# A change to a kernel

A Trainium2 kernel in raw Bass. Each change is traced through the code before it is run; then its result is given, and at the end why.

## The inputs

From the reference program:

~~~python
D_MODEL = 1024
BATCH = 1
SEQ = 128
DEPTH = 2
DEC_BATCH = 1
DEC_SEQ = 256
PAST_LEN = 128
GRID_W = 64
EPS = 1e-6
HEADS_A = 4
DK_A = 128
DV_A = 128
CONV_K = 5
CHUNK_A = 64
HEADS_B = 4
DK_B = 64
DV_B = 128
CHUNK_B = 64
HEADS_C = 8
KV_HEADS_C = 2
HEAD_DIM_C = 64
GROUP_C = HEADS_C // KV_HEADS_C
WINDOW = 128
Q_BLOCK = 128
ROPE_BASE = 10000.0
N_EXPERTS = 16
D_EXPERT = 512
EC_CAPACITY = 2
ADA_CHUNKS = 6
IN_SIZES = (
    HEADS_A * DK_A, HEADS_A * DK_A, HEADS_A * DV_A, HEADS_A * DV_A,
    HEADS_A, HEADS_A, HEADS_A, HEADS_A,
    HEADS_B * DK_B, HEADS_B * DK_B, HEADS_B * DV_B, HEADS_B * DV_B,
    HEADS_B, HEADS_B, HEADS_B, HEADS_B,
    HEADS_C * HEAD_DIM_C, KV_HEADS_C * HEAD_DIM_C, KV_HEADS_C * HEAD_DIM_C,
    D_MODEL, D_MODEL, D_MODEL,
)
N_IN = sum(IN_SIZES)
CONV_CH_A = 2 * HEADS_A * DK_A + HEADS_A * DV_A
kernel_name = "hybrid_diffusion_delta_mlstm_swa_ec_step"
~~~

The reference program's inputs, by name, type and shape:

~~~text
x_prompt: float32 [1, 128, 1024]
x_sample: float32 [1, 256, 1024]
cache_attn_k: float32 [1, 2, 128, 2, 64]
cache_attn_v: float32 [1, 2, 128, 2, 64]
state_delta: float32 [1, 2, 2, 4, 128, 128]
state_mlstm_c: float32 [1, 2, 2, 4, 64, 128]
state_mlstm_n: float32 [1, 2, 2, 4, 64]
state_mlstm_m: float32 [1, 2, 2, 4]
c: float32 [1, 1024]
c_ctx: float32 [1024]
ada_w: float32 [2, 1024, 6144]
ada_b: float32 [2, 6144]
norm1_g: float32 [2, 1024]
norm2_g: float32 [2, 1024]
w_in: float32 [2, 1024, 7456]
conv_qkv_a: float32 [2, 5, 1536]
delta_a_log: float32 [2, 2, 4]
delta_dt_bias: float32 [2, 2, 4]
delta_norm_g: float32 [2, 128]
mlstm_i_bias: float32 [2, 2, 4]
mlstm_f_bias: float32 [2, 2, 4]
mlstm_norm_g: float32 [2, 128]
attn_sink: float32 [2, 8]
w_branch_a: float32 [2, 512, 1024]
w_branch_b: float32 [2, 512, 1024]
w_branch_c: float32 [2, 512, 1024]
w_out: float32 [2, 1024, 1024]
w_router: float32 [2, 1024, 16]
w_expert_gate: float32 [2, 16, 1024, 512]
w_expert_up: float32 [2, 16, 1024, 512]
w_expert_down: float32 [2, 16, 512, 1024]
final_norm_g: float32 [1024]
~~~

## The kernel

This version passes the check below. Parts that the changes do not touch are left out, as marked.

~~~python
from contextlib import ExitStack
import concourse.bass as bass
from concourse import mybir
F32 = mybir.dt.float32
ALU = mybir.AluOpType
ACT = mybir.ActivationFunctionType
AX = mybir.AxisListType.X
D = 1024
KT = D // 128
SEQ, DSEQ, PAST = 128, 256, 128
N = SEQ + DSEQ
TILES = N // 128
GROUPS = ((0, 0, SEQ), (1, SEQ, N))
DEPTH = 2
EPS = 1e-6
H = 4
CH = 64
DKB, VA = 64, 132
CONV_K = 5
PADW = 2 + SEQ + 4 + DSEQ + 2
HC, DC = 8, 64
NE = 16
CAP_S, CAP_P = 2 * DSEQ // NE, 2 * SEQ // NE
ROWS = CAP_S + CAP_P
SLOT_E = 64
NEG = -1.0e30
ADA_BLOCKS = 6 * D // 512
C_QA, C_GATE_A, C_QB, C_VB, C_OB, C_GATE_B, C_QC, C_KC, C_G = 0, 2048, 2064, 2576, 3088, 3600, 3616, 4128, 4384
RING = 4
MIX_BLOCKS = 3 * 3 + 2
HEAD_BLOCKS = ADA_BLOCKS + 9
PLAIN_BLOCKS = HEAD_BLOCKS + MIX_BLOCKS
LAYER_BLOCKS = PLAIN_BLOCKS + 3 * NE
Q_BLOCK = ADA_BLOCKS + 7
def loads_in_slot(last):
    return sum(8 if i == Q_BLOCK else 1 for i in range(last % RING, last + 1, RING))
E_UNROLL = 4
assert PLAIN_BLOCKS % RING == 0 and (3 * E_UNROLL) % RING == 0
BATCHES = ((0, 0, 0), (0, 1, 0), (1, 0, 1), (2, 0, 1), (2, 1, 1), (1, 1, 1))
NB = len(BATCHES)
LEVELS = (1, 2, 4, 8, 16, 32)
class Track:
    def __init__(self, sem, steps, base):
        self.sem, self.steps, self.made, self.base = sem, list(steps), 0, base
        self.per = len(self.steps)
        self.number = {s: i + 1 for i, s in enumerate(self.steps)}
        assert len(self.number) == self.per
    def at(self, l, step):
        return l * self.per + self.base + self.number[step]
    def before(self, l):
        return l * self.per + self.base
    def mark(self, step):
        assert self.steps[self.made % self.per] == step, (self.steps[self.made % self.per], step)
        self.made += 1
        return self.sem
    def looped(self, turns, body):
        self.made += (turns - 1) * body
# ... lines 58 to 99 left out
    where, cols, at = {}, [], 0
# ... lines 101 to 105 left out
def build_step(nc, args):
# ... lines 107 to 111 left out
    ds = bass.ds
    with ExitStack() as ctx:
        def sb(name, words):
            return ctx.enter_context(nc.sbuf_tensor(name, [128, words], F32))
        def sem(name):
            return ctx.enter_context(nc.semaphore(name))
        PS = ctx.enter_context(nc.psum_tensor("PS", [128, 8, 512], F32))
# ... lines 119 to 122 left out
        mod_b = sb("mod", 48 * 2)
        vec_row = sb("vec_row", 128)
        vecT = sb("vecT", 128)
        condT = sb("condT", KT * 2)
        fin_g = sb("fin_g", KT)
        affine = sb("affine", 2 * KT * 2)
        rstd = sb("rstd", N)
        small = sb("small", 1728)
        arena = sb("arena", 22784)
        xT = xT_b[:, :].rearrange("p (k n) -> p k n", k=KT)
        hT = hT_b[:, :].rearrange("p (k n) -> p k n", k=KT)
        mod = mod_b[:, :].rearrange("p (c v) -> p c v", v=2)
        def K(name):
            a, n = where[name]
            return const[:, a:a + n]
        def carve(base, at, *shape):
            n = 1
            for s in shape:
                n *= s
            assert at + n <= base.shape[1], (at, n)
            v = base[:, at:at + n]
            if len(shape) == 2:
                v = v.rearrange("p (a b) -> p a b", a=shape[0])
            if len(shape) == 3:
                v = v.rearrange("p (a b c) -> p a b c", a=shape[0], b=shape[1])
            if len(shape) == 4:
                v = v.rearrange("p (a b c d) -> p a b c d", a=shape[0], b=shape[1], c=shape[2])
            return v
        class Place:
            def __init__(self, base, at=0):
                self.base, self.at = base, at
            def __call__(self, *shape):
                n = 1
                for s in shape:
                    n *= s
                v = carve(self.base, self.at, *shape)
                self.at += n
                return v
        def over(ap, axis, n):
            shape = list(ap.shape)
            shape.insert(axis, n)
            return ap.unsqueeze(axis).broadcast_to(shape)
        P = Place(small)
# ... lines 166 to 204 left out
        A = Place(arena)
        yT = [A(H, N) for _ in range(3)]
        phase0 = A.at
        A = Place(arena, phase0)
# ... lines 209 to 214 left out
        A = Place(arena, phase0 - 2 * H * N)
# ... lines 216 to 219 left out
        A = Place(arena, phase0)
# ... lines 221 to 231 left out
        A = Place(arena, phase0)
# ... lines 233 to 243 left out
        A = Place(arena, phase0)
# ... lines 245 to 248 left out
        A = Place(arena, 0)
        xsT = A(KT, NE, ROWS)
# ... lines 251 to 258 left out
        diag = carve(arena, 0, NE, 128)
        ye = carve(arena, e0, NE // 2, D)
        A = Place(arena, e0 + NE // 2 * D)
        silu_g = A(4, ROWS)
        hidT = A(2, 4, ROWS)
        x_tok = carve(arena, phase0, TILES, D)
        cond_rows = carve(arena, phase0 + TILES * D, 128)
        y_tok = x_tok
        rng = range
        steps = {
            "ring_used": [("block", i) for i in rng(LAYER_BLOCKS)],
            "pre_pe": ["rows", "x"], "pre_act": ["vec", "x"], "pre_dve": ["clear", "x"],
            "ada_pe": ["vec", "mod"], "ada_act": ["vec", "rate"], "ada_dve": ["mod"],
            "nrm_pe": ["ss0", "ss1"], "nrm_act": ["sq0", "sqrt0", "h0", "sq1", "sqrt1", "h1"],
            "nrm_dve": ["rstd0", "xn0", "rstd1", "xn1"],
            "gate_pe": ["proj", "cum"], "gate_act": ["exp", "ln", "ecum"], "gate_dve": ["biased", "lf", "args", "done"],
# ... lines 275 to 315 left out
            + [("sg", j) for j in rng(NE // 2)] + [("xs", k) for k in rng(KT)],
            "rt_pool": ["clear"],
            "cb_pe": [("x", k) for k in rng(KT)], "cb_dve": [("x", k) for k in rng(KT)],
            "ex_pe": [(e, s) for e in rng(NE) for s in ("g", "u", "d")],
            "ex_act": [(e, s) for e in rng(NE) for s in ("silu", "d")],
            "ex_dve": [(e, s) for e in rng(NE) for s in ("hid", "d")],
        }
        def base(name):
            return RING if name == "ring_used" else 7 if name.startswith("ex_") else 1
        T = {name: Track(sem(name), s, base(name)) for name, s in steps.items()}
# ... lines 326 to 335 left out
        apart = {e: sem(f"apart_{e}") for e in ("pe", "pool")}
        VEC_LOADS, STORES = 15, 13
        STATE_LOADS = 12
        def prime(eng, kind):
            for name in by_engine[kind]:
                eng.sem_inc(T[name].sem, base(name))
        def W(eng, l, name, step):
            eng.wait_ge(T[name].sem, T[name].at(l, step))
        def WE(eng, l, eg, name, step, back=0):
            t = T[name]
            per_expert = t.per // NE
            eng.wait_ge(t.sem, t.at(l, step) - back * per_expert + eg * (E_UNROLL * per_expert))
        block = ctx.enter_context(nc.Block())
        @block.sync
        def _(sp):
            def load_block(l, i, src, e=None):
                sp.wait_ge(T["ring_used"].sem, l * LAYER_BLOCKS + 1 + i + (0 if e is None else e * 3))
                kt = src.shape[1]
                dst = ring[:, (i % RING) * KT * 512:(i % RING + 1) * KT * 512].rearrange("p (k n) -> p k n", k=kt)
                sp.dma_start(dst[:, :, 0:src.shape[2]], src).then_inc(slot_in[i % RING], 16)
            def rows(w, l, c0, c1):
                return w[ds(l, 1), :, c0:c1].rearrange("a (k p) n -> p (a k) n", p=128)
            sp.dma_start(const[:, :], consts).then_inc(start_in, 16)
            sp.dma_start(x_tok[:, 0:1, :], x_prompt.rearrange("b (t p) d -> p (b t) d", p=128)).then_inc(start_in, 16)
            sp.dma_start(x_tok[:, 1:3, :], x_sample.rearrange("b (t p) d -> p (b t) d", p=128)).then_inc(start_in, 16)
            sp.dma_start(cond_rows[0:8, :], c_ctx.rearrange("(k p) -> k p", p=128)).then_inc(start_in, 16)
            sp.dma_start(cond_rows[8:16, :], c_lat.rearrange("b (k p) -> (b k) p", p=128)).then_inc(start_in, 16)
            sp.dma_start(cond_rows[16:24, :], final_g.rearrange("(k p) -> k p", p=128)).then_inc(start_in, 16)
            with sp.Fori(0, DEPTH) as l:
                i = 0
                for b in range(ADA_BLOCKS):
                    load_block(l, i, rows(ada_w, l, 512 * b, 512 * b + 512))
                    i += 1
                for c0, c1 in ((0, 512), (512, 1024), (1024, 1536), (1536, 2048), (C_QB, C_QB + 512),
                               (C_VB, C_VB + 512), (C_OB, C_OB + 512), (C_QC, C_QC + 512), (C_KC, C_KC + 256)):
                    if i == Q_BLOCK:
                        sp.wait_ge(T["ring_used"].sem, l * LAYER_BLOCKS + 1 + i)
                        dst = ring[:, (i % RING) * KT * 512:(i % RING + 1) * KT * 512]
                        dst = dst.rearrange("p (k j g c) -> p g j k c", k=KT, j=4, g=2)
                        for g in range(2):
                            for j in range(4):
                                o = c0 + 256 * g + 64 * j
                                sp.dma_start(dst[:, g, j], rows(w_in, l, o, o + 64)).then_inc(slot_in[i % RING], 16)
                    else:
                        load_block(l, i, rows(w_in, l, c0, c1))
                    i += 1
                for r, w in enumerate((w_a, w_b, w_c)):
                    load_block(l, i, rows(w, l, 0, D))
                    for h in range(2):
                        c0 = C_G + r * D + 512 * h
                        load_block(l, i + 1 + h, rows(w_in, l, c0, c0 + 512))
                    i += 3
                for h in range(2):
                    load_block(l, i, rows(w_out, l, 512 * h, 512 * h + 512))
                    i += 1
                with sp.Fori(0, NE // E_UNROLL) as eg:
                    for u in range(E_UNROLL):
                        for n, w in enumerate((w_gate, w_up, w_down)):
                            src = w[ds(l, 1), ds(eg * E_UNROLL + u, 1)].rearrange("a e (k p) n -> p (a e k) n", p=128)
                            load_block(l, i + 3 * u + n, src, eg * E_UNROLL)
            sp.wait_ge(final_act, 2)
            sp.dma_start(y_prompt.rearrange("b (t p) d -> p (b t) d", p=128), y_tok[:, 0:1, :]).then_inc(final_stored, 16)
            sp.dma_start(y_sample.rearrange("b (t p) d -> p (b t) d", p=128), y_tok[:, 1:3, :]).then_inc(final_stored, 16)
            sp.wait_ge(final_stored, 32)
            sp.wait_ge(stored, 16 * STORES * DEPTH)
        @block.gpsimd
        def _(pool):
            prime(pool, "pool")
            with pool.Fori(0, DEPTH) as l:
                count = [0, 0, 0]
                def load(dst, src, which=0, slow=False):
                    pool.sem_inc(apart["pool"], 1)
                    pool.dma_start(dst, src, allow_slow_non_contiguous=slow).then_inc((vec_in, state_in, stored)[which], 16)
                    count[which] += 1
                def bcast(dst, src):
                    load(dst, src.partition_broadcast(128) if len(src.shape) == 1 else src.broadcast_to([128] + list(src.shape[1:])))
# ... lines 412 to 452 left out
                load(new_m[:, ds(l, 1)].rearrange("b a d h -> (b a) d h"), m_state[0:1, 0], 2)
                pool.wait_ge(stored, 16 * 11 + l * (16 * STORES))
                W(pool, l, "ml_dve", ("y", 2))
                W(pool, l, "ml_act", ("yt", 2))
# ... lines 457 to 460 left out
                load(new_v[:, ds(l, 1)].rearrange("b a p h d -> p (b a h d)"), kv_tok[:, 0, 128:256], 2)
                pool.wait_ge(stored, 16 * 13 + l * (16 * STORES))
                W(pool, l, "rt_pe", ("xs", KT - 1))
                W(pool, l, "rt_pe", ("sg", NE // 2 - 1))
                pool.sem_inc(apart["pool"], 1)
                nc.gpsimd.memset(ye[32:64], 0.0)
                nc.gpsimd.memset(ye[96:128], 0.0).then_inc(T["rt_pool"].mark("clear"), 1)
                assert count == [VEC_LOADS, STATE_LOADS, STORES], count
        @block.tensor
        def _(pe):
            mm = nc.tensor.matmul
            ident, ones = K("ident"), K("ones")
            def tr(out, in_, n=128):
                return nc.tensor.transpose(out, in_, ident[0:n, 0:n])
            def block_view(i, kt=KT):
                return ring[:, (i % RING) * KT * 512:(i % RING + 1) * KT * 512].rearrange("p (k n) -> p k n", k=kt)
            def landed(l, i, e=None):
                whole = loads_in_slot(LAYER_BLOCKS - RING + i % RING)
                pe.wait_ge(slot_in[i % RING], l * (16 * whole) + 16 * loads_in_slot(i)
                           + (0 if e is None else e * (48 // RING)))
            def used(i):
                return T["ring_used"].mark(("block", i))
            def channels(i, c, out):
                w = block_view(i)
                for k in range(KT):
                    ins = mm(out, w[:, k, 128 * c:128 * c + 128], hT[:, k, :], start=k == 0, stop=k == KT - 1)
                return ins
            def tokens(i, t, out, c0=0, c1=512):
                w = block_view(i)
                for k in range(KT):
                    ins = mm(out, hT[:, k, 128 * t:128 * t + 128], w[:, k, c0:c1], start=k == 0, stop=k == KT - 1)
                return ins
            def column_sums(l, which):
                W(pe, l, "nrm_act", f"sq{which}")
                for k in range(KT):
                    ins = mm(PS[:, 5, 0:N], ones, norm_sq[:, k, :], start=k == 0, stop=k == KT - 1)
                ins.then_inc(T["nrm_pe"].mark(f"ss{which}"), 1)
            prime(pe, "pe")
            pe.wait_ge(start_in, 16 * 6)
            tr(PS[:, 7, 384:408], cond_rows[0:24, :], 24).then_inc(T["pre_pe"].mark("rows"), 1)
            pe.wait_ge(T["pre_act"].sem, T["pre_act"].at(0, "vec"))
            for k in range(KT):
                for t in range(TILES):
                    ins = tr(PS[:, k, 128 * t:128 * t + 128], x_tok[:, t, 128 * k:128 * k + 128])
            ins.then_inc(T["pre_pe"].mark("x"), 1)
            pe.wait_ge(T["pre_act"].sem, T["pre_act"].at(0, "x"))
            pe.wait_ge(T["pre_dve"].sem, T["pre_dve"].at(0, "x"))
            with pe.Fori(0, DEPTH) as l:
                blk = 0
                pe.wait_ge(vec_in, 16 * VEC_LOADS + l * (16 * VEC_LOADS))
                pe.wait_ge(T["cb_dve"].sem, T["cb_dve"].before(l))
                tr(PS[:, 6, 0:125], vec_row[0:125, :], 125).then_inc(T["ada_pe"].mark("vec"), 1)
                column_sums(l, 0)
                for b in range(ADA_BLOCKS):
                    landed(l, blk)
                    w = block_view(blk)
                    for c in range(4):
                        for k in range(KT):
                            o = 2 * (4 * b + c)
                            ins = mm(PS[:, 7, o:o + 2], w[:, k, 128 * c:128 * c + 128],
                                     condT[:, 2 * k:2 * k + 2], start=k == 0, stop=k == KT - 1)
                    ins.then_inc(used(blk), 1)
                    blk += 1
                pe.drain().then_inc(T["ada_pe"].mark("mod"), 1)
                W(pe, l, "nrm_act", "h0")
                for t in range(TILES):
                    for k in range(KT):
# ... lines 528 to 538 left out
                for j in range(12):
# ... lines 540 to 545 left out
                    if j % 4 == 3:
                        pe.drain().then_inc(used(blk), 1)
                        blk += 1
                W(pe, l, "gate_dve", "done")
                for j in range(8):
                    W(pe, l, "conv_act", ("sq", j))
                    mm(PS[:, j, 0:N], ones, (X if j % 2 else XT).rearrange("p h s -> p (h s)")[:, 0:N],
                       start=True, stop=True).then_inc(T["conv_pe"].mark(("ss", j)), 1)
                W(pe, l, "conv_dve", ("unit", 7))
                for b, (t, d, g) in enumerate(BATCHES):
# ... lines 556 to 594 left out
                    for c in range(2):
                        cc = c if d == 0 else 1 - c
                        ch = slice(CH * cc, CH * cc + CH)
                        S = states[:, g, d]
# ... lines 599 to 829 left out
                for k in range(KT):
# ... lines 831 to 835 left out
                    ins = mm(PS[:, 4 + k % 2, 0:NE * CAP_P], h_tok[:, 0, 128 * k:128 * k + 128], sel[:, 0, :, CAP_S:ROWS],
                             start=True, stop=True)
                    ins.then_inc(T["rt_pe"].mark(("xs", k)), 1)
                base_blk = blk
                with pe.Fori(0, NE // E_UNROLL) as eg:
                    W(pe, l, "rt_dve", ("xs", KT - 1))
                    for u in range(E_UNROLL):
                        for n, name in enumerate(("g", "u")):
                            landed(l, base_blk + 3 * u + n, eg * E_UNROLL)
                            w = block_view(base_blk + 3 * u + n)
                            if n == 0:
                                WE(pe, l, eg, "ex_dve", (u, "hid"), 2)
                            for f in range(4):
                                for k in range(KT):
                                    ins = mm(PS[:, 2 * (u % 2) + n, ROWS * f:ROWS * f + ROWS], w[:, k, 128 * f:128 * f + 128],
                                             xsT[:, k, ds(eg * E_UNROLL + u, 1), :].rearrange("p a r -> p (a r)"),
                                             start=k == 0, stop=k == KT - 1)
                            ins.then_inc(T["ex_pe"].mark((u, name)), 1)
                            pe.drain().then_inc(used(base_blk + 3 * u + n), 1)
                        landed(l, base_blk + 3 * u + 2, eg * E_UNROLL)
                        w = block_view(base_blk + 3 * u + 2, 4)
                        WE(pe, l, eg, "ex_dve", (u, "hid"))
                        WE(pe, l, eg, "ex_dve", (u, "d"), 2)
                        WE(pe, l, eg, "ex_act", (u, "d"), 2)
                        o = SLOT_E * (u % 2)
                        for n in range(2):
                            for f in range(4):
                                ins = mm(PS[o:o + ROWS, 4 + 2 * (u % 2) + n, :], hidT[:, u % 2, f, :], w[:, f, 512 * n:512 * n + 512],
                                         start=f == 0, stop=f == 3)
                        ins.then_inc(T["ex_pe"].mark((u, "d")), 1)
                        pe.drain().then_inc(used(base_blk + 3 * u + 2), 1)
                T["ring_used"].looped(NE // E_UNROLL, 3 * E_UNROLL)
                T["ex_pe"].looped(NE // E_UNROLL, 3 * E_UNROLL)
                W(pe, l, "ex_dve", (NE - 1, "d"))
                W(pe, l, "ex_act", (NE - 1, "d"))
                W(pe, l, "rt_pool", "clear")
# ... lines 872 to 889 left out
        def _(act):
            f = nc.scalar.activation
            flat = lambda v: v.rearrange("p h s -> p (h s)")
            def copy(out, in_):
                return f(out, in_, ACT.Copy)
            def norm(l, which, sh, a):
                if which == 0:
                    act.wait_ge(T["cb_dve"].sem, T["cb_dve"].before(l))
                else:
                    W(act, l, "mix_dve", ("x", KT - 1))
                    W(act, l, "mix_pe", ("o", KT - 1))
                f(norm_sq, xT, ACT.Square).then_inc(T["nrm_act"].mark(f"sq{which}"), 1)
                W(act, l, "nrm_pe", f"ss{which}")
                f(rstd[:, :], PS[:, 5, 0:N], ACT.Sqrt, bias=EPS, scale=1.0 / D).then_inc(T["nrm_act"].mark(f"sqrt{which}"), 1)
                W(act, l, "nrm_dve", f"xn{which}")
                W(act, l, "ada_dve", "mod")
                for k in range(KT):
                    for g, a0, a1 in GROUPS:
                        n = 2 * (KT * which + k) + g
                        ins = f(hT[:, k, a0:a1], hT[:, k, a0:a1], ACT.Identity, bias=mod[:, sh + k, g:g + 1],
                                scale=affine[:, n:n + 1])
                ins.then_inc(T["nrm_act"].mark(f"h{which}"), 1)
            prime(act, "act")
            act.wait_ge(T["pre_pe"].sem, T["pre_pe"].at(0, "rows"))
            f(condT[:, :].rearrange("p (k v) -> p v k", v=2), PS[:, 7, 384:400].rearrange("p (v k) -> p v k", v=2), ACT.Silu)
            copy(fin_g[:, :], PS[:, 7, 400:408]).then_inc(T["pre_act"].mark("vec"), 1)
            act.wait_ge(T["pre_pe"].sem, T["pre_pe"].at(0, "x"))
            copy(xT[:, 0:4, :], PS[:, 0:4, 0:N]).then_inc(T["pre_act"].mark("x"), 1)
            act.wait_ge(T["pre_dve"].sem, T["pre_dve"].at(0, "x"))
            act.drain()
            with act.Fori(0, DEPTH) as l:
                W(act, l, "ada_pe", "vec")
                copy(vecT[:, 0:125], PS[:, 6, 0:125]).then_inc(T["ada_act"].mark("vec"), 1)
                act.wait_ge(vec_in, 16 * VEC_LOADS + l * (16 * VEC_LOADS))
                f(neg_rate, a_log_b, ACT.Exp).then_inc(T["ada_act"].mark("rate"), 1)
                norm(l, 0, 0, 0)
                W(act, l, "gate_dve", "biased")
                f(gates[:, :, 0:8], gates[:, :, 0:8], ACT.Exp, scale=-1.0)
                f(soft, soft, ACT.Exp, scale=-1.0)
# ... lines 929 to 935 left out
                for j in range(13):
                    if j < 12:
# ... lines 938 to 940 left out
                        copy(pads[:, j % 4, 2:2 + SEQ], PS[:, j % 4, 0:SEQ])
                        copy(pads[:, j % 4, 6 + SEQ:6 + N], PS[:, j % 4, SEQ:N]).then_inc(T["conv_act"].mark(("pad", j)), 1)
                    if j:
                        W(act, l, "conv_dve", ("conv", j - 1))
                        f(qkvT[:, j - 1, 0:SEQ], acc[:, (j - 1) % 2, 0:SEQ], ACT.Silu)
                        f(qkvT[:, j - 1, SEQ:N], acc[:, (j - 1) % 2, SEQ + 4:N + 4], ACT.Silu)\
                            .then_inc(T["conv_act"].mark(("silu", j - 1)), 1)
                act.drain()
                for j in range(8):
                    if j >= 2:
                        W(act, l, "conv_pe", ("ss", j - 2))
                    f((X if j % 2 else XT).rearrange("p h s -> p (h s)")[:, 0:N], qkvT[:, j, :], ACT.Square)\
                        .then_inc(T["conv_act"].mark(("sq", j)), 1)
                for j in range(8):
                    W(act, l, "conv_pe", ("ss", j))
# ... lines 956 to 959 left out
                    s = 128.0 if j < 4 else 1.0
                    f(nrm[:, j % 2, 0:N], PS[:, j, 0:N], ACT.Sqrt, bias=EPS * s, scale=s).then_inc(T["conv_act"].mark(("root", j)), 1)
                for b in range(NB):
                    W(act, l, "delta_dve", ("d", b))
# ... lines 964 to 1033 left out
                for t in range(TILES):
                    for u in range(2):
                        W(act, l, "rt_pe", ("ht", t, u))
                        copy(h_tok[:, t, 512 * u:512 * u + 512], PS[:, 5 + u, :]).then_inc(T["rt_act"].mark(("ht", t, u)), 1)
                with act.Fori(0, NE // E_UNROLL) as eg:
                    W(act, l, "rt_pool", "clear")
                    for u in range(E_UNROLL):
                        WE(act, l, eg, "ex_pe", (u, "g"))
                        WE(act, l, eg, "ex_dve", (u, "hid"), 1)
                        f(silu_g.rearrange("p f r -> p (f r)"), PS[:, 2 * (u % 2), 0:4 * ROWS], ACT.Silu)\
                            .then_inc(T["ex_act"].mark((u, "silu")), 1)
                        WE(act, l, eg, "ex_pe", (u, "d"))
                        o = SLOT_E * (u % 2)
                        dst = ye[o:o + ROWS, ds(eg * (E_UNROLL // 2) + u // 2, 1), 0:512].rearrange("p a n -> p (a n)")
                        copy(dst, PS[o:o + ROWS, 4 + 2 * (u % 2), :]).then_inc(T["ex_act"].mark((u, "d")), 1)
                T["ex_act"].looped(NE // E_UNROLL, 2 * E_UNROLL)
            act.wait_ge(final_pe, 1)
            f(rstd[:, :], PS[:, 5, 0:N], ACT.Sqrt, bias=EPS, scale=1.0 / D).then_inc(final_act, 1)
            act.wait_ge(final_pe, 2)
# ... lines 1053 to 1057 left out
        def _(v):
            V = nc.vector
            TT, TS, STT, RED = V.tensor_tensor, V.tensor_scalar, V.scalar_tensor_tensor, V.tensor_reduce
            flat = lambda a: a.rearrange("p h s -> p (h s)")
            def heads(bank):
                return PS[:, bank, :].rearrange("p (h s) -> p h s", h=H)
            def norm(l, which):
                W(v, l, "nrm_act", f"sqrt{which}")
                V.reciprocal(rstd[:, :], rstd[:, :]).then_inc(T["nrm_dve"].mark(f"rstd{which}"), 1)
                v.drain()
                TT(hT, xT, over(rstd[:, :], 1, KT), ALU.mult).then_inc(T["nrm_dve"].mark(f"xn{which}"), 1)
            prime(v, "dve")
            V.memset(bias_b[:, 0:8], 0.0).then_inc(T["pre_dve"].mark("clear"), 1)
            v.wait_ge(T["pre_pe"].sem, T["pre_pe"].at(0, "x"))
            V.tensor_copy(xT[:, 4:8, :], PS[:, 4:8, 0:N]).then_inc(T["pre_dve"].mark("x"), 1)
            v.wait_ge(T["pre_act"].sem, T["pre_act"].at(0, "x"))
            v.drain()
            with v.Fori(0, DEPTH) as l:
                V.memset(pads, 0.0)
                norm(l, 0)
                W(v, l, "ada_pe", "mod")
                W(v, l, "ada_act", "vec")
                TT(mod, PS[:, 7, 0:96].rearrange("p (c v) -> p c v", v=2), over(vecT[:, 0:48], 2, 2), ALU.add)
                v.drain()
                for n in range(2):
                    sc = mod[:, 24 * n + 8:24 * n + 16, :]
                    ins = STT(affine[:, 16 * n:16 * n + 16].rearrange("p (k v) -> p k v", v=2), sc, 1.0,
                              over(vecT[:, 48 + 8 * n:56 + 8 * n], 2, 2), ALU.add, ALU.mult)
                ins.then_inc(T["ada_dve"].mark("mod"), 1)
                W(v, l, "gate_pe", "proj")
                TT(gates, PS[:, 4, 0:96].rearrange("p (t c) -> p t c", c=32), over(bias_b, 1, TILES), ALU.add)
                v.drain()
                STT(soft, gates, -1.0, gates, ALU.mult, ALU.max).then_inc(T["gate_dve"].mark("biased"), 1)
                W(v, l, "gate_act", "ln")
                W(v, l, "ada_act", "rate")
# ... lines 1093 to 1127 left out
                        if k < CONV_K - 1:
                            v.drain()
                    ins.then_inc(T["conv_dve"].mark(("conv", j)), 1)
                for j in range(8):
                    W(v, l, "conv_act", ("root", j))
                    V.reciprocal(nrm[:, j % 2, 0:N], nrm[:, j % 2, 0:N])
                    v.drain()
# ... lines 1135 to 1137 left out
                for b, (t, d, g) in enumerate(BATCHES):
                    tok = slice(128 * t, 128 * t + 128)
                    D_ = T["delta_dve"]
# ... lines 1141 to 1177 left out
                    for c in range(2):
                        cc = c if d == 0 else 1 - c
                        ch = slice(CH * cc, CH * cc + CH)
                        S = states[:, g, d]
# ... lines 1182 to 1215 left out
                for b, (t, d, g) in enumerate(BATCHES):
                    D_ = T["ml_dve"]
# ... lines 1218 to 1270 left out
                    for c in range(2):
                        W(v, l, "ml_pe", ("up", b, c))
                        C_ = Cst[:, g, d, :, 0:129]
# ... lines 1274 to 1398 left out
                for t in range(TILES):
# ... lines 1400 to 1402 left out
                    R = PS[:, 0:4, :].rearrange("p n (e s) -> p (n e) s", s=128)
# ... lines 1404 to 1426 left out
                    v.drain()
                    v.drain().then_inc(T["rt_dve"].mark(("rank", t)), 1)
                for t in range(TILES):
                    TT(sel[:, t], over(K("slot_s" if t else "slot_p"), 1, NE), over(rank[:, t, :], 2, SLOT_E), ALU.is_equal)
                v.drain()
                TT(selG.rearrange("p t e s -> p (t e) s"), sel.rearrange("p t e s -> p (t e) s"),
                   over(aff.rearrange("p t e -> p (t e)"), 2, SLOT_E), ALU.mult).then_inc(T["rt_dve"].mark("sel"), 1)
                for j in range(NE // 2):
                    W(v, l, "rt_pe", ("sg", j))
                    V.tensor_copy(selGT[:, j, :], PS[:, j % 2, 0:N]).then_inc(T["rt_dve"].mark(("sg", j)), 1)
                for k in range(KT):
                    W(v, l, "rt_pe", ("xs", k))
                    V.tensor_copy(xsT[:, k, :, 0:CAP_S], PS[:, 2 + k % 2, :].rearrange("p (e r) -> p e r", e=NE))
                    V.tensor_copy(xsT[:, k, :, CAP_S:ROWS], PS[:, 4 + k % 2, 0:NE * CAP_P].rearrange("p (e r) -> p e r", e=NE))\
                        .then_inc(T["rt_dve"].mark(("xs", k)), 1)
                with v.Fori(0, NE // E_UNROLL) as eg:
                    W(v, l, "rt_pool", "clear")
                    for u in range(E_UNROLL):
                        WE(v, l, eg, "ex_pe", (u, "u"))
                        WE(v, l, eg, "ex_act", (u, "silu"))
                        TT(hidT[:, u % 2].rearrange("p f r -> p (f r)"), silu_g.rearrange("p f r -> p (f r)"),
                           PS[:, 2 * (u % 2) + 1, 0:4 * ROWS], ALU.mult).then_inc(T["ex_dve"].mark((u, "hid")), 1)
                        WE(v, l, eg, "ex_pe", (u, "d"))
                        o = SLOT_E * (u % 2)
                        dst = ye[o:o + ROWS, ds(eg * (E_UNROLL // 2) + u // 2, 1), 512:1024].rearrange("p a n -> p (a n)")
                        V.tensor_copy(dst, PS[o:o + ROWS, 5 + 2 * (u % 2), :]).then_inc(T["ex_dve"].mark((u, "d")), 1)
                T["ex_dve"].looped(NE // E_UNROLL, 2 * E_UNROLL)
                for k in range(KT):
                    W(v, l, "cb_pe", ("x", k))
# ... lines 1456 to 1469 left out
_INS = ["x_prompt", "x_sample", "cache_attn_k", "cache_attn_v", "state_delta", "state_mlstm_c", "state_mlstm_n",
# ... lines 1471 to 1474 left out
_OUTS = [(1, SEQ, D), (1, DSEQ, D), (1, DEPTH, SEQ, 2, DC), (1, DEPTH, SEQ, 2, DC), (1, DEPTH, 2, H, 128, 128),
         (1, DEPTH, 2, H, DKB, 128), (1, DEPTH, 2, H, DKB), (1, DEPTH, 2, H)]
def kernel(**inputs):
# ... lines 1478 to 1483 left out
    for name in _INS:
        a = _np.ascontiguousarray(inputs[name])
        arrays[f"in_{name}_dram"] = a
        args.append(nc.dram_tensor(f"in_{name}_dram", a.shape, _mybir.dt.from_np(a.dtype), kind="ExternalInput").ap())
    a = const_columns()[0]
    arrays["in_consts_dram"] = a
    args.append(nc.dram_tensor("in_consts_dram", a.shape, F32, kind="ExternalInput").ap())
    for i, shape in enumerate(_OUTS):
        args.append(nc.dram_tensor(f"out_{i}_dram", shape, F32, kind="ExternalOutput").ap())
# ... lines 1493 to 1496 left out
~~~

## The check

Each version is built for the chip and then run in the instruction-level simulator with its race detector on. The run must end, and the outputs must be finite and agree with the reference within bounds. A version can fail by a data race, a semaphore race, a deadlock, NaN or inf, wrong values, a read of memory that it has not written, or a refusal by the build. The simulator fills memory that was never written with NaN and refuses most reads of bytes that still belong to an earlier tile.

## Change 1, to the kernel above

~~~diff
--- before.py
+++ after.py
@@ -29,6 +29,7 @@
 RING = 4
 MIX_BLOCKS = 3 * 3 + 2
 HEAD_BLOCKS = ADA_BLOCKS + 9
+ADA_GROUPS = 3
 PLAIN_BLOCKS = HEAD_BLOCKS + MIX_BLOCKS
 LAYER_BLOCKS = PLAIN_BLOCKS + 3 * NE
 Q_BLOCK = ADA_BLOCKS + 7
@@ -127,8 +128,9 @@
         fin_g = sb("fin_g", KT)
         affine = sb("affine", 2 * KT * 2)
         rstd = sb("rstd", N)
-        small = sb("small", 1728)
-        arena = sb("arena", 22784)
+        ada_rows = sb("ada_rows", 512)
+        small = sb("small", 1696)
+        arena = sb("arena", 22304)
         xT = xT_b[:, :].rearrange("p (k n) -> p k n", k=KT)
         hT = hT_b[:, :].rearrange("p (k n) -> p k n", k=KT)
         mod = mod_b[:, :].rearrange("p (c v) -> p c v", v=2)
@@ -259,8 +261,10 @@
         diag = carve(arena, 0, NE, 128)
         ye = carve(arena, e0, NE // 2, D)
         A = Place(arena, e0 + NE // 2 * D)
-        silu_g = A(4, ROWS)
+        silu_g = A(512)
+        hid = A(2, 512)
         hidT = A(2, 4, ROWS)
+        xs_e = A(2, KT, ROWS)
         x_tok = carve(arena, phase0, TILES, D)
         cond_rows = carve(arena, phase0 + TILES * D, 128)
         y_tok = x_tok
@@ -268,7 +272,8 @@
         steps = {
             "ring_used": [("block", i) for i in rng(LAYER_BLOCKS)],
             "pre_pe": ["rows", "x"], "pre_act": ["vec", "x"], "pre_dve": ["clear", "x"],
-            "ada_pe": ["vec", "mod"], "ada_act": ["vec", "rate"], "ada_dve": ["mod"],
+            "ada_pe": ["vec"] + [s for n in rng(3) for s in (("rows", n), ("tr", n))],
+            "ada_act": ["vec", "rate"] + [("rows", n) for n in rng(3)], "ada_dve": [("mod", n) for n in rng(3)],
             "nrm_pe": ["ss0", "ss1"], "nrm_act": ["sq0", "sqrt0", "h0", "sq1", "sqrt1", "h1"],
             "nrm_dve": ["rstd0", "xn0", "rstd1", "xn1"],
             "gate_pe": ["proj", "cum"], "gate_act": ["exp", "ln", "ecum"], "gate_dve": ["biased", "lf", "args", "done"],
@@ -316,8 +321,9 @@
             + [("sg", j) for j in rng(NE // 2)] + [("xs", k) for k in rng(KT)],
             "rt_pool": ["clear"],
             "cb_pe": [("x", k) for k in rng(KT)], "cb_dve": [("x", k) for k in rng(KT)],
-            "ex_pe": [(e, s) for e in rng(NE) for s in ("g", "u", "d")],
-            "ex_act": [(e, s) for e in rng(NE) for s in ("silu", "d")],
+            "ex_pool": [(e, "xs") for e in rng(NE)],
+            "ex_pe": [(e, "t") for e in rng(NE)],
+            "ex_act": [(e, s) for e in rng(NE) for s in ("silu", "ht", "d")],
             "ex_dve": [(e, s) for e in rng(NE) for s in ("hid", "d")],
         }
         def base(name):
@@ -341,6 +347,9 @@
                 eng.sem_inc(T[name].sem, base(name))
         def W(eng, l, name, step):
             eng.wait_ge(T[name].sem, T[name].at(l, step))
+        def WB(eng, l, eg, i, back=0):
+            t = T["ring_used"]
+            eng.wait_ge(t.sem, t.at(l, ("block", i)) - 3 * back + eg * (3 * E_UNROLL))
         def WE(eng, l, eg, name, step, back=0):
             t = T[name]
             per_expert = t.per // NE
@@ -363,11 +372,16 @@
             sp.dma_start(cond_rows[16:24, :], final_g.rearrange("(k p) -> k p", p=128)).then_inc(start_in, 16)
             with sp.Fori(0, DEPTH) as l:
                 i = 0
-                for b in range(ADA_BLOCKS):
-                    load_block(l, i, rows(ada_w, l, 512 * b, 512 * b + 512))
-                    i += 1
+                def load_ada(i, n):
+                    for b in range(4 * n, 4 * n + 4):
+                        load_block(l, i + b % 4, rows(ada_w, l, 512 * b, 512 * b + 512))
+                    return i + 4
+                i = load_ada(i, 0)
                 for c0, c1 in ((0, 512), (512, 1024), (1024, 1536), (1536, 2048), (C_QB, C_QB + 512),
                                (C_VB, C_VB + 512), (C_OB, C_OB + 512), (C_QC, C_QC + 512), (C_KC, C_KC + 256)):
+                    if c0 == 1536:
+                        i = load_ada(i, 1)
+                        i = load_ada(i, 2)
                     if i == Q_BLOCK:
                         sp.wait_ge(T["ring_used"].sem, l * LAYER_BLOCKS + 1 + i)
                         dst = ring[:, (i % RING) * KT * 512:(i % RING + 1) * KT * 512]
@@ -465,6 +479,14 @@
                 pool.sem_inc(apart["pool"], 1)
                 nc.gpsimd.memset(ye[32:64], 0.0)
                 nc.gpsimd.memset(ye[96:128], 0.0).then_inc(T["rt_pool"].mark("clear"), 1)
+                with pool.Fori(0, NE // E_UNROLL) as eg:
+                    W(pool, l, "rt_dve", ("xs", KT - 1))
+                    for u in range(E_UNROLL):
+                        WB(pool, l, eg, PLAIN_BLOCKS + 3 * u + 1, 2)
+                        pool.sem_inc(apart["pool"], 1)
+                        nc.gpsimd.tensor_copy(xs_e[:, u % 2], xsT[:, :, ds(eg * E_UNROLL + u, 1), :].rearrange("p k a r -> p k (a r)"))\
+                            .then_inc(T["ex_pool"].mark((u, "xs")), 1)
+                T["ex_pool"].looped(NE // E_UNROLL, E_UNROLL)
                 assert count == [VEC_LOADS, STATE_LOADS, STORES], count
         @block.tensor
         def _(pe):
@@ -511,17 +533,25 @@
                 pe.wait_ge(T["cb_dve"].sem, T["cb_dve"].before(l))
                 tr(PS[:, 6, 0:125], vec_row[0:125, :], 125).then_inc(T["ada_pe"].mark("vec"), 1)
                 column_sums(l, 0)
-                for b in range(ADA_BLOCKS):
-                    landed(l, blk)
-                    w = block_view(blk)
-                    for c in range(4):
+                def ada_group(blk, n, bank):
+                    for b in range(4):
+                        landed(l, blk)
+                        w = block_view(blk)
                         for k in range(KT):
-                            o = 2 * (4 * b + c)
-                            ins = mm(PS[:, 7, o:o + 2], w[:, k, 128 * c:128 * c + 128],
-                                     condT[:, 2 * k:2 * k + 2], start=k == 0, stop=k == KT - 1)
-                    ins.then_inc(used(blk), 1)
-                    blk += 1
-                pe.drain().then_inc(T["ada_pe"].mark("mod"), 1)
+                            for q in range(4):
+                                ins = mm(PS[32 * q:32 * q + 2, bank, 128 * b:128 * b + 128], condT[:, 2 * k:2 * k + 2],
+                                         w[:, k, 128 * q:128 * q + 128], start=k == 0, stop=k == KT - 1)
+                        ins.then_inc(used(blk), 1)
+                        blk += 1
+                    pe.drain().then_inc(T["ada_pe"].mark(("rows", n)), 1)
+                    return blk
+                def ada_turn(n, bank):
+                    W(pe, l, "ada_act", ("rows", n))
+                    for b in range(4):
+                        ins = tr(PS[:, bank, 128 * b:128 * b + 128], ada_rows[:, 128 * b:128 * b + 128])
+                    ins.then_inc(T["ada_pe"].mark(("tr", n)), 1)
+                blk = ada_group(blk, 0, 7)
+                ada_turn(0, 7)
                 W(pe, l, "nrm_act", "h0")
                 for t in range(TILES):
                     for k in range(KT):
@@ -546,6 +576,11 @@
                     if j % 4 == 3:
                         pe.drain().then_inc(used(blk), 1)
                         blk += 1
+                W(pe, l, "conv_act", ("silu", 11))
+                for n in (1, 2):
+                    blk = ada_group(blk, n, 3 + n)
+                    ada_turn(n, 3 + n)
+                W(pe, l, "ada_dve", ("mod", 2))
                 W(pe, l, "gate_dve", "done")
                 for j in range(8):
                     W(pe, l, "conv_act", ("sq", j))
@@ -840,32 +875,33 @@
                 with pe.Fori(0, NE // E_UNROLL) as eg:
                     W(pe, l, "rt_dve", ("xs", KT - 1))
                     for u in range(E_UNROLL):
-                        for n, name in enumerate(("g", "u")):
-                            landed(l, base_blk + 3 * u + n, eg * E_UNROLL)
-                            w = block_view(base_blk + 3 * u + n)
-                            if n == 0:
-                                WE(pe, l, eg, "ex_dve", (u, "hid"), 2)
-                            for f in range(4):
-                                for k in range(KT):
-                                    ins = mm(PS[:, 2 * (u % 2) + n, ROWS * f:ROWS * f + ROWS], w[:, k, 128 * f:128 * f + 128],
-                                             xsT[:, k, ds(eg * E_UNROLL + u, 1), :].rearrange("p a r -> p (a r)"),
-                                             start=k == 0, stop=k == KT - 1)
-                            ins.then_inc(T["ex_pe"].mark((u, name)), 1)
-                            pe.drain().then_inc(used(base_blk + 3 * u + n), 1)
-                        landed(l, base_blk + 3 * u + 2, eg * E_UNROLL)
-                        w = block_view(base_blk + 3 * u + 2, 4)
+                        gu = base_blk + 3 * u
+                        WE(pe, l, eg, "ex_pool", (u, "xs"))
+                        landed(l, gu, eg * E_UNROLL)
+                        landed(l, gu + 1, eg * E_UNROLL)
+                        for k in range(KT):
+                            for n in range(2):
+                                ins = mm(PS[64 * n:64 * n + ROWS, u % 2, :],
+                                         xs_e[:, u % 2, k, :],
+                                         block_view(gu + n)[:, k, :], start=k == 0, stop=k == KT - 1)
+                                if k == KT - 1:
+                                    ins.then_inc(used(gu + n), 1)
                         WE(pe, l, eg, "ex_dve", (u, "hid"))
+                        pe.sem_inc(apart["pe"], 1)
+                        for f in range(4):
+                            ins = tr(PS[:, 2 + u % 2, ROWS * f:ROWS * f + ROWS], hid[0:ROWS, u % 2, 128 * f:128 * f + 128], ROWS)
+                        ins.then_inc(T["ex_pe"].mark((u, "t")), 1)
+                        landed(l, gu + 2, eg * E_UNROLL)
+                        WE(pe, l, eg, "ex_act", (u, "ht"))
                         WE(pe, l, eg, "ex_dve", (u, "d"), 2)
                         WE(pe, l, eg, "ex_act", (u, "d"), 2)
-                        o = SLOT_E * (u % 2)
-                        for n in range(2):
-                            for f in range(4):
-                                ins = mm(PS[o:o + ROWS, 4 + 2 * (u % 2) + n, :], hidT[:, u % 2, f, :], w[:, f, 512 * n:512 * n + 512],
-                                         start=f == 0, stop=f == 3)
-                        ins.then_inc(T["ex_pe"].mark((u, "d")), 1)
-                        pe.drain().then_inc(used(base_blk + 3 * u + 2), 1)
+                        for f in range(4):
+                            for n in range(2):
+                                ins = mm(PS[64 * n:64 * n + ROWS, 4 + u % 2, :], hidT[:, u % 2, f, :],
+                                         block_view(gu + 2, 4)[:, f, 512 * n:512 * n + 512], start=f == 0, stop=f == 3)
+                        ins.then_inc(used(gu + 2), 1)
                 T["ring_used"].looped(NE // E_UNROLL, 3 * E_UNROLL)
-                T["ex_pe"].looped(NE // E_UNROLL, 3 * E_UNROLL)
+                T["ex_pe"].looped(NE // E_UNROLL, E_UNROLL)
                 W(pe, l, "ex_dve", (NE - 1, "d"))
                 W(pe, l, "ex_act", (NE - 1, "d"))
                 W(pe, l, "rt_pool", "clear")
@@ -892,6 +928,13 @@
             flat = lambda v: v.rearrange("p h s -> p (h s)")
             def copy(out, in_):
                 return f(out, in_, ACT.Copy)
+            def ada_out(n, bank):
+                W(act, l, "ada_pe", ("rows", n))
+                if n:
+                    W(act, l, "ada_pe", ("tr", n - 1))
+                for q in range(4):
+                    ins = copy(ada_rows[32 * q:32 * q + 2, :], PS[32 * q:32 * q + 2, bank, :])
+                ins.then_inc(T["ada_act"].mark(("rows", n)), 1)
             def norm(l, which, sh, a):
                 if which == 0:
                     act.wait_ge(T["cb_dve"].sem, T["cb_dve"].before(l))
@@ -902,7 +945,7 @@
                 W(act, l, "nrm_pe", f"ss{which}")
                 f(rstd[:, :], PS[:, 5, 0:N], ACT.Sqrt, bias=EPS, scale=1.0 / D).then_inc(T["nrm_act"].mark(f"sqrt{which}"), 1)
                 W(act, l, "nrm_dve", f"xn{which}")
-                W(act, l, "ada_dve", "mod")
+                W(act, l, "ada_dve", ("mod", which * 2))
                 for k in range(KT):
                     for g, a0, a1 in GROUPS:
                         n = 2 * (KT * which + k) + g
@@ -922,6 +965,7 @@
                 copy(vecT[:, 0:125], PS[:, 6, 0:125]).then_inc(T["ada_act"].mark("vec"), 1)
                 act.wait_ge(vec_in, 16 * VEC_LOADS + l * (16 * VEC_LOADS))
                 f(neg_rate, a_log_b, ACT.Exp).then_inc(T["ada_act"].mark("rate"), 1)
+                ada_out(0, 7)
                 norm(l, 0, 0, 0)
                 W(act, l, "gate_dve", "biased")
                 f(gates[:, :, 0:8], gates[:, :, 0:8], ACT.Exp, scale=-1.0)
@@ -945,6 +989,8 @@
                         f(qkvT[:, j - 1, 0:SEQ], acc[:, (j - 1) % 2, 0:SEQ], ACT.Silu)
                         f(qkvT[:, j - 1, SEQ:N], acc[:, (j - 1) % 2, SEQ + 4:N + 4], ACT.Silu)\
                             .then_inc(T["conv_act"].mark(("silu", j - 1)), 1)
+                ada_out(1, 4)
+                ada_out(2, 5)
                 act.drain()
                 for j in range(8):
                     if j >= 2:
@@ -1038,15 +1084,17 @@
                 with act.Fori(0, NE // E_UNROLL) as eg:
                     W(act, l, "rt_pool", "clear")
                     for u in range(E_UNROLL):
-                        WE(act, l, eg, "ex_pe", (u, "g"))
-                        WE(act, l, eg, "ex_dve", (u, "hid"), 1)
-                        f(silu_g.rearrange("p f r -> p (f r)"), PS[:, 2 * (u % 2), 0:4 * ROWS], ACT.Silu)\
-                            .then_inc(T["ex_act"].mark((u, "silu")), 1)
-                        WE(act, l, eg, "ex_pe", (u, "d"))
+                        gu = PLAIN_BLOCKS + 3 * u
+                        WB(act, l, eg, gu + 1)
+                        f(silu_g[64:64 + ROWS], PS[0:ROWS, u % 2, :], ACT.Silu).then_inc(T["ex_act"].mark((u, "silu")), 1)
+                        WE(act, l, eg, "ex_pe", (u, "t"))
+                        copy(hidT[:, u % 2].rearrange("p f r -> p (f r)"), PS[:, 2 + u % 2, 0:4 * ROWS])\
+                            .then_inc(T["ex_act"].mark((u, "ht")), 1)
+                        WB(act, l, eg, gu + 2)
                         o = SLOT_E * (u % 2)
                         dst = ye[o:o + ROWS, ds(eg * (E_UNROLL // 2) + u // 2, 1), 0:512].rearrange("p a n -> p (a n)")
-                        copy(dst, PS[o:o + ROWS, 4 + 2 * (u % 2), :]).then_inc(T["ex_act"].mark((u, "d")), 1)
-                T["ex_act"].looped(NE // E_UNROLL, 2 * E_UNROLL)
+                        copy(dst, PS[0:ROWS, 4 + u % 2, :]).then_inc(T["ex_act"].mark((u, "d")), 1)
+                T["ex_act"].looped(NE // E_UNROLL, 3 * E_UNROLL)
             act.wait_ge(final_pe, 1)
             f(rstd[:, :], PS[:, 5, 0:N], ACT.Sqrt, bias=EPS, scale=1.0 / D).then_inc(final_act, 1)
             act.wait_ge(final_pe, 2)
@@ -1067,6 +1115,7 @@
                 v.drain()
                 TT(hT, xT, over(rstd[:, :], 1, KT), ALU.mult).then_inc(T["nrm_dve"].mark(f"xn{which}"), 1)
             prime(v, "dve")
+            V.memset(ada_rows[:, :], 0.0)
             V.memset(bias_b[:, 0:8], 0.0).then_inc(T["pre_dve"].mark("clear"), 1)
             v.wait_ge(T["pre_pe"].sem, T["pre_pe"].at(0, "x"))
             V.tensor_copy(xT[:, 4:8, :], PS[:, 4:8, 0:N]).then_inc(T["pre_dve"].mark("x"), 1)
@@ -1075,15 +1124,23 @@
             with v.Fori(0, DEPTH) as l:
                 V.memset(pads, 0.0)
                 norm(l, 0)
-                W(v, l, "ada_pe", "mod")
+                def ada_mod(n, bank):
+                    W(v, l, "ada_pe", ("tr", n))
+                    out = mod[:, 16 * n:16 * n + 16, :].rearrange("p (b q) v -> p b q v", q=4)
+                    src = PS[:, bank, :].rearrange("p (b q r) -> p b q r", b=4, q=4)[:, :, :, 0:2]
+                    for g in range(2):
+                        ins = TT(out[:, :, :, g], src[:, :, :, g],
+                                 vecT[:, 16 * n:16 * n + 16].rearrange("p (b q) -> p b q", q=4), ALU.add)
+                    if n == 1:
+                        ins.then_inc(T["ada_dve"].mark(("mod", n)), 1)
+                        return
+                    v.drain()
+                    m = n // 2
+                    STT(affine[:, 16 * m:16 * m + 16].rearrange("p (k v) -> p k v", v=2),
+                        mod[:, 24 * m + 8:24 * m + 16, :], 1.0, over(vecT[:, 48 + 8 * m:56 + 8 * m], 2, 2),
+                        ALU.add, ALU.mult).then_inc(T["ada_dve"].mark(("mod", n)), 1)
                 W(v, l, "ada_act", "vec")
-                TT(mod, PS[:, 7, 0:96].rearrange("p (c v) -> p c v", v=2), over(vecT[:, 0:48], 2, 2), ALU.add)
-                v.drain()
-                for n in range(2):
-                    sc = mod[:, 24 * n + 8:24 * n + 16, :]
-                    ins = STT(affine[:, 16 * n:16 * n + 16].rearrange("p (k v) -> p k v", v=2), sc, 1.0,
-                              over(vecT[:, 48 + 8 * n:56 + 8 * n], 2, 2), ALU.add, ALU.mult)
-                ins.then_inc(T["ada_dve"].mark("mod"), 1)
+                ada_mod(0, 7)
                 W(v, l, "gate_pe", "proj")
                 TT(gates, PS[:, 4, 0:96].rearrange("p (t c) -> p t c", c=32), over(bias_b, 1, TILES), ALU.add)
                 v.drain()
@@ -1128,6 +1185,8 @@
                         if k < CONV_K - 1:
                             v.drain()
                     ins.then_inc(T["conv_dve"].mark(("conv", j)), 1)
+                ada_mod(1, 4)
+                ada_mod(2, 5)
                 for j in range(8):
                     W(v, l, "conv_act", ("root", j))
                     V.reciprocal(nrm[:, j % 2, 0:N], nrm[:, j % 2, 0:N])
@@ -1442,14 +1501,14 @@
                 with v.Fori(0, NE // E_UNROLL) as eg:
                     W(v, l, "rt_pool", "clear")
                     for u in range(E_UNROLL):
-                        WE(v, l, eg, "ex_pe", (u, "u"))
+                        gu = PLAIN_BLOCKS + 3 * u
                         WE(v, l, eg, "ex_act", (u, "silu"))
-                        TT(hidT[:, u % 2].rearrange("p f r -> p (f r)"), silu_g.rearrange("p f r -> p (f r)"),
-                           PS[:, 2 * (u % 2) + 1, 0:4 * ROWS], ALU.mult).then_inc(T["ex_dve"].mark((u, "hid")), 1)
-                        WE(v, l, eg, "ex_pe", (u, "d"))
+                        TT(hid[0:ROWS, u % 2, :], silu_g[64:64 + ROWS], PS[64:64 + ROWS, u % 2, :], ALU.mult)\
+                            .then_inc(T["ex_dve"].mark((u, "hid")), 1)
+                        WB(v, l, eg, gu + 2)
                         o = SLOT_E * (u % 2)
                         dst = ye[o:o + ROWS, ds(eg * (E_UNROLL // 2) + u // 2, 1), 512:1024].rearrange("p a n -> p (a n)")
-                        V.tensor_copy(dst, PS[o:o + ROWS, 5 + 2 * (u % 2), :]).then_inc(T["ex_dve"].mark((u, "d")), 1)
+                        V.tensor_copy(dst, PS[64:64 + ROWS, 4 + u % 2, :]).then_inc(T["ex_dve"].mark((u, "d")), 1)
                 T["ex_dve"].looped(NE // E_UNROLL, 2 * E_UNROLL)
                 for k in range(KT):
                     W(v, l, "cb_pe", ("x", k))
~~~

### Trace

1. Hunks in order.
- Constants: `ADA_GROUPS = 3` is added and read by no printed line.
- Buffers: `ada_rows` (512 words) is new, `small` goes 1728 to 1696, `arena` 22784 to 22304. Net: 512 - 32 - 480 = 0 words.
- Arena tail: `silu_g` becomes 512 words, `hid` (2, 512) and `xs_e` (2, 8, 48) are new.
- Steps: `ada_pe`, `ada_act`, `ada_dve` are split by group n = 0..2; `ex_pool` is new; `ex_pe` has one step per expert, `ex_act` three.
- `WB` waits on `ring_used`.
- SP: ada blocks are loaded as 0-3 and 7-14.
- Pool: a copy loop fills `xs_e`.
- PE: `ada_group` and `ada_turn` on banks 7, 4, 5; experts use banks 0-1 (gate/up), 2-3 (transpose), 4-5 (down).
- ACT: `ada_out` on banks 7, 4, 5, `norm` waits `("mod", which * 2)`, and the expert body changes.
- DVE: memset of `ada_rows`, `ada_mod`, and a new expert body.

2. Space. The net growth is zero words. Whether `small` and `arena` still satisfy `assert at + n <= base.shape[1]` depends on `e0` and on the places in left-out lines, so it cannot be formed.

3. Do loads and uses still agree? SP: ada 0-3, then columns 0, 512, 1024 as blocks 4, 5, 6, then ada 7-14, column 1536 as 15, QB 16, VB 17, OB 18, QC 19. `Q_BLOCK` = 12 + 7 = 19, so the eight-load block keeps its index. PE: group 0 uses 0-3, the `j in range(12)` loop releases 4, 5, 6, and groups 1 and 2 use 7-14. Block i waits `l*80 + 1 + i`, which is block i-4 released on a base of 4. The order agrees.

4. Ada arithmetic. `PS[32q:32q+2, bank, 128b:128b+128]` takes `condT` (128 x 2) against `w[:, k, 128q:128q+128]`. The four q groups interleave over k in one bank, each in its own quadrant. The Trainium skill's PSUM page limits the clearing by a first matmul to bank x written quadrants, so no group loses its bits; a later b starts only after earlier columns are complete. Transposed, column `128b + 32q + g` holds chunk `16n + 4b + q`, and `ada_mod` adds `vecT[:, 16n:16n+16]` viewed (b q). The first chunk is 0, a middle one (n=1, b=2, q=1) is 25, the last is 47. Values are right. Partitions of `ada_rows` outside the pairs come from `V.memset(ada_rows[:, :], 0.0)`, before DVE's `pre_dve` "x", which ACT waits for.

5. Start of layer 0: in which order do PE and ACT meet the new waits? ACT issues:
`W(act, l, "ada_pe", "vec")`, the `vecT` copy, the `vec_in` wait, the `rate` Exp, then `ada_out(0, 7)`, then `norm(l, 0, 0, 0)`.
`ada_out` opens with `W(act, l, "ada_pe", ("rows", n))`. `ada_pe` has seven steps, base 1, and ("rows", 0) is number 2, so ACT waits for 3.

6. Who brings `ada_pe` to 3? PE issues the `vec` transpose (1 to 2), then `column_sums(l, 0)`, an unchanged line, and only then `ada_group(blk, 0, 7)`, whose drain marks ("rows", 0). Could PE pass `column_sums`? It opens with `W(pe, l, "nrm_act", f"sq{which}")`: `nrm_act` base 1, "sq0" number 1, so PE waits for 2. `prime` gives 1.

7. Who brings `nrm_act` to 2? Only `f(norm_sq, xT, ACT.Square).then_inc(T["nrm_act"].mark("sq0"), 1)` inside ACT's `norm`, which now stands after `ada_out(0, 7)`. So:
- ACT stands at `ada_pe` >= 3 with the value 2, and sq0 is behind that wait.
- PE stands at `nrm_act` >= 2 with the value 1, and rows 0 is behind that wait.
Could another engine help? SP increments only DMA semaphores. DVE's `norm(l, 0)` waits for "sqrt0", itself later on ACT. Pool primes only its own tracks and marks neither semaphore. Each waiting engine runs its stream in order. The old code had no ACT wait on PE's ada work before sq0: ACT waited `ada_dve` "mod" only after sq0 and sqrt0. The cycle closes for every timing, at l = 0.

8. Are earlier waits able to fail first? `pre_pe`, `pre_act` and `pre_dve` keep their order. The DVE memset of `ada_rows` touches bytes nothing else uses until `ada_out`. ACT's `vec` needs PE's transpose, which needs `vec_in` from Pool and `cb_dve` at its base; neither changes. Nothing printed ahead of the cycle is new in a harmful way.

9. Groups 1 and 2, had they been reached: PE waits ("silu", 11) and writes banks 4 and 5 before `W(pe, l, "gate_dve", "done")`. ("silu", 11) follows ("conv", 11) on DVE, and "done" is marked before the end of that loop, since no mark of it is printed after it; ACT's gate work also precedes its conv loop. ACT reaches `ada_out(1, 4)` after issuing silu 11, so no second cycle arises. `ada_rows` is rewritten only after ("tr", n - 1).

10. Expert loop. Pool's `WB(..., 2)` for u = 0, eg = 0 waits `l*80 + 32`, already met; u = 2 waits `l*80 + 38`, the release of block 33, expert 0's up matmul, so `xs_e[:, 0]` is free. For eg = 3, u = 3 it is `l*80 + 41 + 36 = l*80 + 77`, block 72, expert 13's up; right. PE writes partitions 0-47 and 64-111 of bank u % 2, separate quadrants. DVE reads `silu_g[64:112]` and one PSUM input, which is legal. `silu_g` is rewritten after ACT's wait on ("t") of the same u, which follows hid. `hidT` is rewritten after ACT's previous waits on block gu + 2 releases. Counts: `ex_act` 12 x 4 = 48, `ex_pe` and `ex_pool` 4 x 4 = 16. This part holds, apart from the overlay of `xs_e`, whose neighbours are in left-out lines.

11. Weighing. The cycle of steps 5-7 is met on the first layer, on every schedule, before any ada matmul. The only item that could come sooner is a space assertion hidden in left-out lines, for which nothing printed speaks. The forecast is a deadlock: ACT waits for ("rows", 0) while PE waits for "sq0".

Verdict before the run: it deadlocks (chance of passing: 2 in 100).

### Result

The version deadlocked.

~~~text
DeadlockException: Deadlock detected!
simulate(): machine quiescent with 47 timeline(s) still parked — deadlock:
  core 0 I-4542: parked on SemWait { wait: SyncWait { sync_type: semaphore, id: 104, ant_name: Some("ada_pe"), wait_mode: sem_ge_reg, wait_value: None, wait_reg: Some("Activation_tmp_4539") }, receive_overhead_ns: 8 }
  core 0 I-564: parked on SemWait { wait: SyncWait { sync_type: semaphore, id: 117, ant_name: Some("delta_act"), wait_mode: sem_ge_reg, wait_value: None, wait_reg: Some("Pool_tmp_561") }, receive_overhead_ns: 35 }
  core 0 I-5675: parked on SemWait { wait: SyncWait { sync_type: semaphore, id: 108, ant_name: Some("nrm_act"), wait_mode: sem_ge_reg, wait_value: None, wait_reg: Some("DVE_tmp_5672") }, receive_overhead_ns: 7 }
[cut]
~~~

## Trying a fix

Steps 5 to 7 found this fault: the Activation line parked on "ada_pe" is `ada_out(0, 7)` waiting for 3. The DVE line on "nrm_act" and the Pool line on "delta_act" wait downstream; PE's own line is not in the cut message. Moving `column_sums(l, 0)` behind `ada_group` frees both.

~~~diff
--- before.py
+++ after.py
@@ -533,5 +533,4 @@
                 pe.wait_ge(T["cb_dve"].sem, T["cb_dve"].before(l))
                 tr(PS[:, 6, 0:125], vec_row[0:125, :], 125).then_inc(T["ada_pe"].mark("vec"), 1)
-                column_sums(l, 0)
                 def ada_group(blk, n, bank):
                     for b in range(4):
@@ -552,4 +551,5 @@
                     ins.then_inc(T["ada_pe"].mark(("tr", n)), 1)
                 blk = ada_group(blk, 0, 7)
+                column_sums(l, 0)
                 ada_turn(0, 7)
                 W(pe, l, "nrm_act", "h0")
~~~

PE now marks ("rows", 0) without needing "sq0", so ACT passes `ada_out(0, 7)`, issues the Square, and PE then passes `column_sums`. Bank 7 is written earlier, but the `pre_act`, `pre_dve` and `cb_dve` waits still stand ahead of it, and the column sums use bank 5. No count or space changes. The remaining risk is a fault hidden so far: the overlay of `xs_e` or `hid`, the quadrant-interleaved sums, or banks 4 and 5 used in left-out lines. Chance of passing: 77 in 100.

The patched version failed with a data race.

~~~text
RaceCondition: Serialization hazard (Pool instruction with Q7 core 0 writing SBUF partitions 32-47 then Pool instruction with Q7 core 2 writing SBUF partitions 32-47): the earlier instruction is Pool instruction #76 and engine Pool is only synchronized with Pool instructions through #52 when the current instruction issues; two Q7 cores both reading, or both writing, the same 16 SBUF partitions at the same time can corrupt data and hang the Pool engine (seen on trn2 hardware). Make the Pool engine wait for the earlier instruction's completion before it issues the current one.
Earlier instruction:
I-730 :  PL Memset out=[dt.float32@arena_set+722944:[[22304, 32], [1, 8192]]] mode=Const constant=0 
Current instruction:
I-752 :  PL TensorCopy out=[dt.float32@arena_set+19328:[[22304, 128], [1, 384]]] in=[dt.float32@arena_set:R[Pool_tmp_759][[22304, 128], [768, 8], [1, 48]]]  update:S[ex_pool]++1
~~~

### A second try, on top of the first

The first fault is gone: the run got past the ada start and now shows a second fault that the deadlock hid. Memset I-730 is `nc.gpsimd.memset(ye[32:64], 0.0)`. Its Q7 cores are counted from partition 32, so core 0 writes 32-47. TensorCopy I-752 is the new copy into `xs_e`, which starts at partition 0, so there core 2 writes 32-47. The new Pool loop waits on `rt_dve` and, through `WB`, on `ring_used`; neither follows the memsets, and `apart` is only incremented. Pool is thus synchronized only through #52, while the memset is #76. The `ye[96:128]` memset is the same slip, core 0 against core 6 on 96-111. This repair makes Pool wait for both. The later memset already marks `rt_pool` "clear", and both memsets use cores 0 and 1 in queue order, so one wait suffices.

~~~diff
--- before.py
+++ after.py
@@ -480,4 +480,5 @@
                 nc.gpsimd.memset(ye[32:64], 0.0)
                 nc.gpsimd.memset(ye[96:128], 0.0).then_inc(T["rt_pool"].mark("clear"), 1)
+                W(pool, l, "rt_pool", "clear")
                 with pool.Fori(0, NE // E_UNROLL) as eg:
                     W(pool, l, "rt_dve", ("xs", KT - 1))
~~~

Pool waits for `rt_pool` to reach l + 2, which its own preceding memset supplies, so no cycle arises and no count changes. Every `xs_e` copy then follows both memsets. In layer 1 the memsets follow `rt_pe` "xs", which PE reaches only after its `ex_pool` waits of layer 0, so the reverse pair should be ordered too. Copies among themselves use equal core layouts. What remains is a later fault in the expert body or in the ada groups 1 and 2. Chance of passing: 80 in 100.

The patched version passed the check.

The pass bears out both moves in the simulator; the patched version was not run on a chip. The first try's run reached the Pool copies, so the cycle was gone, and the `rt_pool` wait then removed the race on both memsets. In each layer the first Square and column sums can no longer run before ada group 0, and the copies no longer overlap the memsets. The second try's "neither follows the memsets" holds for the first two copies of a layer only: from u = 2 of the first turn on, the `ring_used` wait needs a release that PE makes after its `ex_pool` wait for the layer's first copy, which Pool issues after the memsets.

## Why change 1 failed

In the failing version each engine's stream meets its own waits in program order, and each missing increment lies behind the other engine's wait; this comes from the code. Before the change ACT waited for `ada_dve` "mod" only after sq0 and sqrt0, so `column_sums` could stand ahead of the ada matmuls.

The second fault has its own rule. Pool compute instructions are split over Q7 cores, counted from the operand's start partition, as the message shows with core 0 on 32-47. Each core starts its next share without waiting for the others; the Trainium skill's GPSIMD Engine Reference says this, and asks for a wait on the producer's completion semaphore where an instruction reads partitions that a different core wrote. Here the message reports two different cores writing the same partitions. By its addresses `ye` and `xs_e` are disjoint bytes, so the hazard goes by partitions and not by bytes. Before the change the printed Pool code had no compute instruction after the memsets within a layer, so their "clear" mark served the other engines alone.

A chip would hang on the first fault too (not run); the Trainium skill's page on debugging hangs lists unsatisfiable semaphore waits as a cause.

The trace in hindsight. The forecast was right, by the true cause. Steps 5 to 7 decided it.

Step 7 has one false phrase: "The old code had no ACT wait on PE's ada work before sq0". ACT already had `W(act, l, "ada_pe", "vec")` there, as step 5 lists; it is harmless because PE marks `vec` before `column_sums`. The true fact is that no wait on the ada matmuls stood there.

Step 10 ends with "This part holds", apart from the overlay of `xs_e`. That is false: the first try's run raced in the expert part, where the Pool copy had no wait on the memsets of `ye`. The step checked when `xs_e` is free to be rewritten, and did not compare the copy with the Pool instructions ahead of it. For the same reason step 11 missed a fault that the deadlock hid, though the verdict did not depend on it.

Steps 2 and 9 and the overlay of `xs_e` leaned on left-out lines. The built program answers the space doubt of step 2, and the patched version supports step 9 and the overlay in the simulator only.

To carry over. When a handoff between two engines is inserted ahead of an existing one, write both streams' waits and marks in issue order and check that the two awaited marks do not each lie behind the other engine's wait.
